# A change to a kernel

A Trainium2 kernel in raw Bass. Each change is traced through the code before it is run; then its result is given, and at the end why.

## The inputs

From the reference program:

~~~python
D_MODEL = 1024
BATCH = 1
SEQ = 256
DEPTH = 1
DEC_BATCH = 8
DEC_SEQ = 4
PAST_LEN = 1024
PAGE_SIZE = 128
MIX_W = D_MODEL
POOL_W = MIX_W // 2
POOL_WINDOWS = (2, 4, 8, 16)
N_POOL_GROUPS = 4
POOL_GW = POOL_W // N_POOL_GROUPS
POOL_STATE = 15
ATT_W = MIX_W - POOL_W
HEAD_DIM = 128
N_HEADS = ATT_W // HEAD_DIM
IDX_HEADS = 8
IDX_DIM = 64
TOPK_MAX = 256
ROPE_THETA = 10000.0
Q_BLOCK = 128
N_KEYS = 128
N_EXPERTS = N_KEYS * N_KEYS
PEER_HEADS = 8
PEER_TOPK = 16
PEER_QDIM = 256
PEER_HALF = PEER_QDIM // 2
PEER_BLOCK = 128
EPS = 1e-6
SPLIT_SIZES = (POOL_W, N_HEADS * HEAD_DIM, HEAD_DIM, HEAD_DIM, IDX_HEADS * IDX_DIM, IDX_DIM, IDX_HEADS)
IN_W = POOL_W + N_HEADS * HEAD_DIM + 2 * HEAD_DIM + IDX_HEADS * IDX_DIM + IDX_DIM + IDX_HEADS
kernel_name = "hybrid_pool_dsa_peer_step"
_drawn_inputs = setup_inputs
def setup_inputs(seed: int = 0) -> dict:
    key = jax.random.key(seed)
    ks = jax.random.split(key, 24)
    f32 = jnp.float32
    n_pages = PAST_LEN // PAGE_SIZE
    n_used = DEC_BATCH * n_pages
    n_pool = (n_used * 5 + 3) // 4
    nrm = lambda k, shape, s: jax.random.normal(k, shape, f32) * s
    perm = jax.random.permutation(ks[0], n_pool)[:n_used]
    return {
        "x_prompt": nrm(ks[1], (BATCH, SEQ, D_MODEL), 1.0),
        "x_sample": nrm(ks[2], (DEC_BATCH, DEC_SEQ, D_MODEL), 1.0),
        "cache_k": nrm(ks[3], (DEPTH, n_pool, PAGE_SIZE, HEAD_DIM), 1.0),
        "cache_v": nrm(ks[4], (DEPTH, n_pool, PAGE_SIZE, HEAD_DIM), 1.0),
        "cache_ik": nrm(ks[5], (DEPTH, n_pool, PAGE_SIZE, IDX_DIM), 1.0),
        "state_pool": nrm(ks[6], (DEPTH, DEC_BATCH, POOL_STATE, POOL_W), 1.0),
        "page_table": perm.reshape(DEC_BATCH, n_pages).astype(jnp.int32),
        "norm1_g": 1.0 + nrm(ks[7], (DEPTH, D_MODEL), 0.02),
        "w_in": nrm(ks[8], (DEPTH, D_MODEL, IN_W), D_MODEL ** -0.5),
        "q_norm_g": 1.0 + nrm(ks[9], (DEPTH, HEAD_DIM), 0.02),
        "k_norm_g": 1.0 + nrm(ks[10], (DEPTH, HEAD_DIM), 0.02),
        "w_pool": nrm(ks[11], (DEPTH, N_POOL_GROUPS, POOL_GW, POOL_GW), POOL_GW ** -0.5),
        "pool_scale": 1.0 + nrm(ks[12], (DEPTH, POOL_W), 0.1),
        "w_o": nrm(ks[13], (DEPTH, MIX_W, D_MODEL), MIX_W ** -0.5),
        "norm2_g": 1.0 + nrm(ks[14], (DEPTH, D_MODEL), 0.02),
        "w_pq": nrm(ks[15], (DEPTH, D_MODEL, PEER_HEADS * PEER_QDIM), D_MODEL ** -0.5),
        "sub_keys": nrm(ks[16], (DEPTH, PEER_HEADS, 2, N_KEYS, PEER_HALF), PEER_HALF ** -0.5),
        "expert_u": nrm(ks[17], (DEPTH, N_EXPERTS, D_MODEL), D_MODEL ** -0.5),
        "expert_v": nrm(ks[18], (DEPTH, N_EXPERTS, D_MODEL), 0.35),
    }
def setup_inputs(seed=0):
    import zlib
    import numpy as np
    out = dict(_drawn_inputs(seed))
    spreads = {}
    factors = {'q_norm_g': 5.968, 'norm2_g': 2.8}
    for name, (base, spread) in spreads.items():
        noise = np.random.default_rng([zlib.crc32(name.encode()), seed]).standard_normal(out[name].shape)
        drawn = base * np.exp(spread * noise) if base else spread * noise
        out[name] = __import__('jax').numpy.asarray(drawn.astype(out[name].dtype))
    for name, factor in factors.items():
        out[name] = (out[name] * factor).astype(out[name].dtype)
    return out
~~~

## The kernel

This version passes the check below. Parts that the changes do not touch are left out, as marked.

~~~python
from contextlib import ExitStack
import numpy as np
import concourse.bass as bass
from concourse import mybir
ALU = mybir.AluOpType
ACT = mybir.ActivationFunctionType
AX = mybir.AxisListType.X
F32 = mybir.dt.float32
F32R = mybir.dt.float32r
BF16 = mybir.dt.bfloat16
I32 = mybir.dt.int32
U32 = mybir.dt.uint32
P = 128
BANK = 512
# ... lines 15 to 19 left out
def shape_constants(SEQ, DB, DS, PAST, NH, HD, IH, ID, NST):
    NT = SEQ + DB * DS
# ... lines 22 to 47 left out
    causal_new = np.where(np.arange(DS)[None, :] <= (np.arange(DB * DS) % DS)[:, None], 0.0, NEG).astype(np.float32)
    fold = np.zeros((DB * DS, DB // 4, P), np.float32)
    own = np.zeros((P, DB // 4, DB), np.float32)
    for g in range(DB // 4):
        for j in range(4):
            for h in range(IH):
                for s in range(DS):
                    row = 32 * j + h * DS + s
                    fold[(4 * g + j) * DS + s, g, row] = 1.0
                    own[row, g, 4 * g + j] = 1.0
    iota = np.tile(np.arange(P, dtype=np.float32)[None], (P, 1))
    return dict(c_rope=rope, c_band=band, c_band_state=band_state, c_band_new=band_new, c_causal=causal,
                c_causal_new=causal_new, c_fold=fold, c_own=own, c_ident=np.eye(P, dtype=np.float32), c_iota=iota)
class Named(dict):
    def __init__(self, nc, ctx):
        self.nc, self.ctx = nc, ctx
    def __missing__(self, name):
        self[name] = self.ctx.enter_context(self.nc.semaphore(name))
        return self[name]
# ... lines 67 to 73 stand in the diff
    DS = k_sample.shape[2]
    D = x_t.shape[0] * x_t.shape[1]
    HD, PAGE = cache_kt.shape[2:]
    ID = cache_ikt.shape[2]
# ... lines 78 to 81 left out
    NH = (D - PW) // HD
    NK = keys_t.shape[2]
# ... lines 84 to 88 left out
    KC = D // P
    NS = DB * DS
    NT = SEQ + NS
    TILES = ((0, P), (P, P), (SEQ, NS))
# ... lines 93 to 106 left out
    psum = ctx.enter_context(nc.psum_tensor("psum", [P, 8, BANK], F32))
# ... lines 108 to 110 left out
    def at(name, off, shape, dt=F32):
        n = int(np.prod(shape[1:])) * (2 if dt == BF16 else 4)
        assert off * 4 + n <= WORDS * 4, (name, off, n, WORDS)
        high[0] = max(high[0], off * 4 + n)
        return nc.alloc_sbuf_tensor_at(name, shape, dt, offset=base + off * 4)
    cur = [0]
# ... lines 117 to 121 left out
    ident = take("ident", [P, P])
    iota16 = take("iota16", [P, P], BF16)
    gains = take("gains", [P, 2 * KC + NG])
    NU = NK
# ... lines 126 to 139 left out
    cur[0] = W0
# ... lines 141 to 143 left out
    band_state = take("band_state", [DB * NST, NG, NS])
    band_new = take("band_new", [NS, NG, NS])
# ... lines 146 to 154 left out
    assert cur[0] <= W0 + DB * NPG * HD <= W0 + 3 * KC * ZQ
    cur[0] = W0 + DB * NPG * HD
    SLICES = 4
# ... lines 158 to 163 stand in the diff
    prob_p = take("prob_p", [P, NH, SEQ])
    sr_s = at("sr_s", cur[0], [P, 4, NK])
    probT = take("probT", [P, NPG, P])
# ... lines 167 to 169 left out
    cur[0] = Z0
# ... lines 171 to 173 left out
    iqT = at("iqT", A1, [P, IH // 2, SEQ])
    ikT_p = at("ikT_p", A1 + IH // 2 * SEQ, [P, SEQ])
    sq2 = at("sq2", A1, [P, KC, NT])
    h2 = take("h2", [P, KC, NT])
    xT = take("xT", [P, KC, NT])
# ... lines 179 to 181 left out
    cur[0] = F0 + NK * NT
# ... lines 183 to 193 left out
    cur[0] = F0 + NK * NT + 8 * D
# ... lines 195 to 206 left out
    cur[0] = F0 + NK * NT + 10 * D
# ... lines 208 to 214 left out
    cur[0] = F0 + NK * NT + 10 * D + 2 * KC * NT
# ... lines 216 to 222 left out
    cur[0] = T0
# ... lines 224 to 228 left out
    cur[0] = Z0 + 2 * RSLOTS * NK
# ... lines 230 to 233 left out
    cur[0] = D0
# ... lines 235 to 238 left out
    cur[0] = F0
    RING = 4
    store = take("store", [P, NU, NT])
    w_raw = at("w_raw", cur[0], [P, RING, KC, P])
# ... lines 243 to 253 stand in the diff
    fab_ps = psum[:, 0, P:P + 2 * RH * TK].rearrange("p (c n) -> p c n", c=2)
    top_ps = psum[:, 0, 3 * P:3 * P + 3 * RH].rearrange("p (t h) -> p t h", t=3)
    sum_ps = psum[:, 0, 3 * P + 3 * RH:3 * P + 6 * RH].rearrange("p (t h) -> p t h", t=3)
# ... lines 257 to 263 stand in the diff
    def bc(ap, axis, n):
        a = ap.unsqueeze(axis)
# ... lines 266 to 272 stand in the diff
    K_POOL = DB * NPG - K_SP
    UNITS = ((0, 2), (0, 3), (0, 1), (1, 2), (1, 3), (1, 1), (0, 0), (1, 0))
    CHUNKS = (0, 2, 4, 6, 1, 3, 5, 7)
# ... lines 276 to 280 left out
    G_STEPS = NT // NB
    G_END = G_AT + G_STEPS
    LAST = 2 * NU
    assert G_AT % RING == 0 and G_END % RING == 0 and G_END <= NU - RING
    v_rows = expert_v.rearrange("a (n p) d -> (a n) p d", p=P)
    gain_loads = [(pages[0:1, :], page_table.rearrange("b n -> (b n)").unsqueeze(0)), (gains[:, :], gain_cols)]
    early_loads = [
        (rope[0:NS, 2, :], c_rope[SEQ:NT, :]), (rope[:, 0:2, :], c_rope[0:SEQ, :].rearrange("(t p) c -> p t c", p=P)),
# ... lines 289 to 298 left out
    def page_loads(eng, first, cache, dst, width, sem, pages_n):
        with eng.Fori(0, pages_n // 4) as i:
            pg = [eng.value_load(pages[0:1, bass.ds(4 * i + (first + u), 1)], min_val=0, max_val=NPOOL - 1)
                  for u in range(4)]
            for u in range(4):
                eng.dma_start(dst[:, bass.ds((4 * i + (first + u)) * width, width)],
                              cache[0, bass.ds(pg[u], 1), :, :].rearrange("a p d -> (a p) d")).then_inc(sem, 16)
    def ik_loads(eng, first, n, sem="ik_in"):
        page_loads(eng, first, cache_ikt, ikT[:].rearrange("p b k -> p (b k)"), PAGE, S[sem], n)
# ... lines 308 to 314 left out
    with nc.Block() as block:
        @block.sync
        def _(sp):
            for k in range(0, KC, 2):
                sp.dma_start(xT[:, k:k + 2, :], x_t[:, k:k + 2, :]).then_inc(S[f"x_in{k // 2}"], 16)
            sp.dma_start(ident[:], c_ident).then_inc(S["ident_in"], 16)
# ... lines 321 to 326 left out
            sp.dma_start(pool_sample[0, :, 0:NST - DS, :], state_pool[0, :, DS:NST, :]).then_inc(S["out_done"], 16)
# ... lines 328 to 371 left out
            sp.dma_start(pool_prompt[0, 0], z[P - NST:P, 1, 0:PW]).then_inc(S["rows_out"], 16)
# ... lines 373 to 384 left out
            def load_u(row, slot):
                sp.dma_start(w_raw[:, slot], expert_ut[bass.ds(row, 1)].rearrange("a p c j -> p (a c) j")
                             ).then_inc(w_in_ring[slot], 16)
            def load_v(row, slot):
                sp.dma_start(w_raw[:, slot].rearrange("p c j -> p (c j)"),
                             v_rows[bass.ds(row, 1)].rearrange("a p d -> (a p) d")).then_inc(w_in_ring[slot], 16)
# ... lines 391 to 395 left out
            for n in range(FRONT):
                sp.wait_ge(S["prod_done"], n + 1)
                load_u(n + RING, n % RING)
                if n % 3 == 1 and n < 9:
# ... lines 400 to 407 stand in the diff
                    load_u(RING * m + s, s)
            with sp.Fori(0, NU // RING) as m:
                for s in range(RING):
# ... lines 411 to 420 stand in the diff
                n = in_.shape[0]
                return pe.transpose(out, in_, ident[0:n, 0:n])
            pe.wait_ge(S["ones_set"], 1)
# ... lines 424 to 433 left out
            def z_prompt(i, first=0, last=KC):
                if i >= 4 and first == 0:
                    pe.wait_ge(S["zp_copied"], i - 3)
                for k in range(first, last):
# ... lines 438 to 440 left out
            for k in range(KC):
                pe.wait_ge(S["hT_ready"], k + 1)
                pe.wait_ge(S[f"w_in_in{k}"], 32)
                for j in range(4):
                    mm = pe.matmul(psum[32 * j:32 * j + 32, 0, 0:ZQ], hT[:, k, SEQ:NT],
                                   w_cols(j, k), start=(k == 0), stop=(k == KC - 1),
                                   tile_position=(0, 32 * j), skip_group_check=True)
# ... lines 448 to 453 left out
            def scores_s(g, q, keys, new, banks):
                for lo, w, bank in ((0, BANK, banks[0]), (BANK, BANK, banks[1]), (PAST, DS, banks[2])):
                    for j in range(4):
                        k = new(4 * g + j) if lo == PAST else keys(4 * g + j)[:, lo:lo + w]
                        mm = pe.matmul(psum[32 * j:32 * j + 32, bank, 0:w],
                                       q[:, 4 * g + j].rearrange("p h s -> p (h s)"), k, start=True, stop=True,
                                       skip_group_check=True, tile_position=(0, 32 * j))
# ... lines 461 to 472 left out
            tr(psum[:, 3, c0 + NH * n:c0 + (NH + 1) * n], z[0:n, 2, O_K:O_K + HD]).then_inc(S["heads_s_psum"], 1)
# ... lines 474 to 512 left out
            def prompt_idx(t):
# ... lines 514 to 516 left out
                for h in range(IH // 2):
                    for half in range(2):
                        rows = slice(ID * half, ID * (half + 1))
# ... lines 520 to 552 left out
            for g in range(NG):
# ... lines 554 to 557 left out
                pe.matmul(psum[:, bank, 0:REACH], z[:, 0, cols], band0[:, g, :], start=True, stop=False,
                          skip_group_check=True)
                pe.matmul(psum[:, bank, P:SEQ], z[:, 1, cols], band1[:, g, :], start=False, stop=True,
                          skip_group_check=True)
# ... lines 562 to 582 left out
            def wo_first(q):
                slice_in(q)
                for a in range(2):
                    c = CHUNKS[2 * q + a]
                    for k in range(4):
                        mm = pe.matmul(wo_bank(c), w_slice[:, q].rearrange("p (a k) j -> p a k j", a=2)[:, a, k, :],
                                       catT[:, k, 0:SEQ], start=(k == 0 and c % 2 == 0), stop=False,
                                       skip_group_check=True)
# ... lines 591 to 659 left out
            def sample_probs(g):
                pe.wait_ge(S["pnew_ready"], g + 1)
# ... lines 662 to 665 left out
                tr(psum[0:NS, 6 + g, P:2 * P], pnew[:, g, :]).then_inc(S["sT_psum"], 1)
            def sample_values(g):
                pe.wait_ge(S["v_in"], 16 * DB * NPG)
                pe.wait_ge(S["sT_copied"], g + 1)
                for n in range(-1, NPG):
                    for j in range(4):
                        rows = slice(32 * j, 32 * j + 32)
                        a, b = ((pnewT[:, g, rows], z[0:NS, 2, O_V:O_V + HD]) if n < 0 else
                                ((probT_s, probT)[g][:, n, rows], v_cache[:, 4 * g + j, n, :]))
                        mm = pe.matmul(psum[rows, 6 + g, 0:HD], a, b, start=(n < 0), stop=(n == NPG - 1),
                                       tile_position=(0, 32 * j), skip_group_check=True)
                mm.then_inc(S["ys_psum"], 1)
            def sample_heads():
                for g in range(2):
                    pe.wait_ge(S["ys_rows_copied"], g + 1)
                    tr(psum[:, 2 + g, 0:P], ys_rows[:, g, :]).then_inc(S["ysT_psum"], 1)
            def sample_wo():
                pe.wait_ge(S["w_o_in"], 16 * KC)
                pe.wait_ge(S["ys_copied"], 2)
                for k in range(KC):
                    for j in range(4):
                        mm = pe.matmul(psum[32 * j:32 * j + 32, 6, 0:2 * P], catT[:, k, SEQ:NT],
                                       w_o_sb[:, 4 * (k // 4) + j, :, k % 4, :], start=(k == 0), stop=(k == KC - 1),
                                       tile_position=(0, 32 * j), skip_group_check=True)
# ... lines 690 to 730 left out
            def rq_s(i):
# ... lines 732 to 735 left out
                for k in range(KC):
                    for j in range(4):
                        mm = pe.matmul(psum[32 * j:32 * j + 32, 6, 0:P], h2[:, k, SEQ:NT], w_slice[:, j, k, :],
                                       start=(k == 0), stop=(k == KC - 1), tile_position=(0, 32 * j),
                                       skip_group_check=True)
                mm.then_inc(S["rq_s_psum"], 1)
            def rq_s_t(i):
# ... lines 743 to 745 left out
                tr(psum[:, 7, 0:P], q_rows[:, i % 2, :]).then_inc(S["q_tr_psum"], 1)
            def rs_s(i):
                pe.wait_ge(S["q_tr_copied"], i + 1)
                for j in range(4):
                    mm = pe.matmul(psum[32 * i:32 * i + 32, 0, j * NK:(j + 1) * NK],
                                   q_tr[:, i % 2, 32 * j:32 * j + 32], keysT[:, 4 * i + j, :], start=True, stop=True,
                                   skip_group_check=True, tile_position=(0, 32 * i))
                mm.then_inc(S["rs_s_psum"], 1)
            def prod_u(s, n, free=True):
                pe.wait_ge(S["w_hi_ready"], n + 1)
                pe.wait_ge(S["w_lo_ready"], n + 1)
                if free:
                    pe.wait_ge(S["act_free"], n - 3)
                i = 0
                for c in range(KC):
                    for a, b in ((w_hi, h_hi), (w_hi, h_lo), (w_lo, h_hi)):
# ... lines 762 to 764 left out
                mm.then_inc(S["prod_done"], 1)
            def spread(s, k, free=True):
                pe.wait_ge(S["hot_ready"], k + 1)
                if free:
                    pe.wait_ge(S["g_done"], k - 1)
                for b in range(NB):
# ... lines 771 to 776 stand in the diff
                if n == 2:
                    pe.wait_ge(S["rs_copied"], 4)
                prod_u(n % RING, n, n >= RING)
                if n < 12 and n % 3 == 1:
                    rq_s(n // 3)
                if n < 12 and n % 3 == 2:
# ... lines 783 to 791 stand in the diff
                for a in range(3):
                    mm = tr(psum[0:m, SLOT_BANKS[t], a * P:(a + 1) * P],
                            slots[:, t, a].rearrange("p h k -> p (h k)")[:, 0:m])
                mm.then_inc(S["slots_psum"], 1)
            with pe.Fori(SLOTS_AT // RING, G_AT // RING) as m:
# ... lines 797 to 802 left out
            with pe.Fori(G_AT // RING + 1, G_END // RING) as m:
                for s in range(RING):
                    prod_u(s, RING * m + s)
                    spread(s, RING * m + (s - G_AT))
            with pe.Fori(G_END // RING, NU // RING) as m:
                for s in range(RING):
                    prod_u(s, RING * m + s)
            def prod_v(s, v, first=False, last=False):
                pe.wait_ge(S["w_hi_ready"], v + (NU + 1))
# ... lines 812 to 826 stand in the diff
                    mm.then_inc(S["prod_done"], 1)
            for s in range(RING):
                prod_v(s, s, first=(s == 0))
            with pe.Fori(1, NU // RING - 1) as m:
                for s in range(RING):
                    prod_v(s, RING * m + s)
            for s in range(RING):
                prod_v(s, NU - RING + s, last=(s == RING - 1))
        @block.scalar
        def _(act):
            def copy(out, in_):
                return act.activation(out, in_, ACT.Copy)
            for c in range(KC):
                act.wait_ge(S[f"x_in{c // 2}"], 16)
                act.activation(sq[:, c, :], xT[:, c, :], ACT.Square).then_inc(S["sq_ready"], 1)
# ... lines 842 to 849 left out
            def copy_z(i):
                t, j = UNITS[i]
                act.wait_ge(S["zp_done"], i + 1)
                copy(z[:, t, ZQ * j:ZQ * (j + 1)], psum[:, 4 + (i + 1) % 4, 0:ZQ]).then_inc(S["zp_copied"], 1)
# ... lines 854 to 857 left out
            def copy_heads(t):
# ... lines 859 to 864 left out
                copy(qkT[:, 0:NH, cols], psum[:, 0, :].rearrange("p (h t) -> p h t", h=NH)).then_inc(S["heads_copied"], 1)
# ... lines 866 to 880 left out
            copy(w_fold[:].rearrange("p a b -> p (a b)"), psum[:, 2, 0:2 * NS]).then_inc(S["w_fold_copied"], 1)
# ... lines 882 to 887 left out
            copy(score_s[:, PAST:KEYS], psum[0:NS, 2, 0:DS]).then_inc(S["score_s_copied"], 1)
# ... lines 889 to 892 left out
            def idx_relu(t):
                act.wait_ge(S["idx_psum"], t + 1)
                out = (rel_p0, rel_p1)[t][:].rearrange("p h k -> p (h k)")
                rows = (psum[:, 5:7, :], psum[:, 0:4, :])[t].rearrange("p a b -> p (a b)")
                act.activation(out, rows, ACT.Relu).then_inc(S["idx_relu"], 1)
# ... lines 898 to 901 left out
            for g in range(NG):
                act.wait_ge(S["pool_d_psum"], g + 1)
                copy(dT[:, g, :], psum[:, 4 + (g + 1) % 4, 0:NT]).then_inc(S["pool_d_copied"], 1)
# ... lines 905 to 936 left out
            for i, c in enumerate(CHUNKS):
                act.wait_ge(S["x1_prompt"], i + 1)
                act.activation(sq2[:, c, 0:SEQ], xT[:, c, 0:SEQ], ACT.Square).then_inc(S["sq2_ready"], 1)
            act.wait_ge(S["rstd2_half"], 1)
            act.activation(rstd_a[:, 0:SEQ], rstd_b[:, 0:SEQ], ACT.Sqrt).then_inc(S["rstd2_root"], 1)
            def copy_log(g):
# ... lines 943 to 945 left out
                copy(log_s[:, g, PAST:KEYS], psum[:, few, 0:DS]).then_inc(S["log_s_copied"], 1)
            def split_w(s, q, n, free=True):
                act.wait_ge(w_in_ring[s], 16 * q)
                if free:
                    act.wait_ge(S["prod_done"], n - 3)
                copy(w_hi[:, s], w_raw[:, s]).then_inc(S["w_hi_ready"], 1)
            def copy_q(r):
# ... lines 953 to 955 left out
                copy(q_ring[:, r % 2, :], psum[:, r % 2, 0:SEQ]).then_inc(S["rq_copied"], 1)
# ... lines 957 to 960 left out
            def copy_sT(g):
# ... lines 962 to 964 left out
                copy(pnewT[:, g, :], psum[0:NS, 6 + g, P:2 * P]).then_inc(S["sT_copied"], 1)
# ... lines 966 to 970 left out
            copy(h_hi[:, :, 0:SEQ], h2[:, :, 0:SEQ]).then_inc(S["h_hi_p"], 1)
# ... lines 972 to 988 left out
            for g in range(2):
                act.wait_ge(S["ys_psum"], g + 1)
                copy(ys_rows[:, g, :], psum[:, 6 + g, 0:HD]).then_inc(S["ys_rows_copied"], 1)
# ... lines 992 to 999 left out
            copy(wo_rows[:].rearrange("p a b -> p (a b)"), psum[:, 6, 0:2 * P]).then_inc(S["wo_rows_copied"], 1)
            act.wait_ge(S["x1_ready"], 1)
            act.activation(sq2[:, :, SEQ:NT], xT[:, :, SEQ:NT], ACT.Square).then_inc(S["sq2_s_ready"], 1)
# ... lines 1003 to 1007 left out
            copy(h_hi[:, :, SEQ:NT], h2[:, :, SEQ:NT]).then_inc(S["h_hi_s"], 1)
# ... lines 1009 to 1014 left out
            def ahead(m, s, free=True):
                n = RING * m + s
                act.wait_ge(S["prod_done"], n + 1)
                act.activation(store[:, bass.ds(n, 1)].rearrange("p a t -> p (a t)"), psum[:, 2 + s, 0:NT], ACT.Gelu
                               ).then_inc(S["act_free"], 1)
                next_w(s, m, n, free)
            def gated(m, s, done=NT):
                n = RING * m + s
                act.wait_ge(S["prod_done"], n + 1)
                a = act.activation(psum[:, 2 + s, 0:done], psum[:, 2 + s, 0:done], ACT.Gelu)
                if done < NT:
                    a = act.activation(store[:, n, done:NT], psum[:, 2 + s, done:NT], ACT.Gelu)
                a.then_inc(S["act_ready"], 1)
                next_w(s, m, n)
            for n in range(FRONT):
                ahead(n // RING, n % RING, n > 0)
                if n < 12 and n % 3 == 1:
# ... lines 1032 to 1035 left out
                    copy(q_rows[:, i % 2, :], psum[:, 6, 0:P]).then_inc(S["rq_s_copied"], 1)
                if n < 12 and n % 3 == 2:
                    i = n // 3
                    act.wait_ge(S["q_tr_psum"], i + 1)
# ... lines 1040 to 1045 stand in the diff
            with act.Fori(FRONT // RING, EXP_AT // RING) as m:
                for s in range(RING):
                    ahead(m, s)
            act.wait_ge(S["rexp_in"], 3)
# ... lines 1050 to 1054 left out
            with act.Fori(EXP_AT // RING, SLOTS_AT // RING) as m:
                for s in range(RING):
                    ahead(m, s)
            for t in range(3):
                act.wait_ge(S["slots_psum"], t + 1)
                if t < 2:
                    for i, dst in enumerate((iT, jT, wT)):
                        a = copy(dst[:, t * P:(t + 1) * P], psum[:, SLOT_BANKS[t], i * P:(i + 1) * P])
                else:
                    for j in range(4):
                        for i, dst in enumerate((iT, jT, wT)):
                            a = copy(dst[32 * j:32 * j + 32, SEQ:NT],
                                     psum[0:32, SLOT_BANKS[t], i * P + 32 * j:i * P + 32 * j + 32])
                a.then_inc(S["slots_copied"], 1)
            with act.Fori(SLOTS_AT // RING, G_AT // RING) as m:
                for s in range(RING):
                    ahead(m, s)
            for k in range(G_STEPS):
                gated((G_AT + k) // RING, k % RING, weighed(k))
            with act.Fori(G_END // RING, NU // RING - 1) as m:
                for s in range(RING):
                    gated(m, s)
# ... lines 1077 to 1083 stand in the diff
                if s >= 2:
                    act.wait_ge(S["g_done"], G_STEPS)
                    high_ag(s - 2, s - 2, False)
            act.wait_ge(S["act_free"], NU)
            for s in range(RING):
                high_ag((s + 2) % RING, s + 2, s >= 2)
                next_w(s, NU // RING, NU + s)
            with act.Fori(1, NU // RING - 1) as m:
                for s in range(RING):
                    high_ag((s + 2) % RING, RING * m + (s + 2))
                    next_w(s, m + NU // RING, RING * m + (NU + s))
            m = NU // RING - 1
            for s in range(RING):
                if s < 2:
                    high_ag((s + 2) % RING, RING * m + s + 2)
                if s < 1:
                    next_w(s, m + NU // RING, RING * m + NU + s)
        @block.gpsimd
        def _(pool):
# ... lines 1103 to 1115 left out
            for i, t in enumerate(ORDER):
# ... lines 1117 to 1135 left out
                if i == 0:
                    pool.wait_ge(S["idx_rope_done"], 1)
                    for g in range(2):
                        pool.tensor_tensor(fold_iw[:, g, :].rearrange("t (j h s) -> t j h s", j=4, s=DS),
                                           fold[:, g, :].rearrange("t (j h s) -> t j h s", j=4, s=DS),
                                           iw[0:NS, 2, :].unsqueeze(1).unsqueeze(3).to_broadcast([NS, 4, IH, DS]),
                                           ALU.mult).then_inc(S["fold_iw_ready"], 1)
            def k_loads(first, n):
                page_loads(pool, first, cache_kt, kT[:].rearrange("p b k -> p (b k)"), PAGE, S["k_in_pool"], n)
# ... lines 1145 to 1147 left out
            pool.tensor_tensor(diag0[:], bc(ident[:], 1, IH), bc(iw[:, 0, :], 2, P), ALU.mult
                               ).then_inc(S["diag_ready"], 1)
            pool.tensor_tensor(diag1[:], bc(ident[:], 1, IH), bc(iw[:, 1, :], 2, P), ALU.mult
# ... lines 1151 to 1153 left out
            def v_loads(first, n):
                page_loads(pool, first, cache_v, v_cache[:].rearrange("p b n d -> p (b n d)"), HD, S["v_in"], n)
            pool.wait_ge(S["pool_y_psum"], NG)
            v_loads(0, V_FIRST)
# ... lines 1158 to 1163 stand in the diff
                pool.wait_ge(S["w_hi_ready"], n + 1)
                pool.tensor_tensor(w_lo[:, s], w_raw[:, s], w_hi[:, s].bitcast(F32), ALU.subtract
                                   ).then_inc(S["w_lo_ready"], 1)
            low_w(0, 0)
            pool.wait_ge(S["h_hi_s"], 1)
            pool.tensor_tensor(h_lo[:, :, SEQ:NT], h2[:, :, SEQ:NT], h_hi[:, :, SEQ:NT].bitcast(F32), ALU.subtract
                               ).then_inc(S["h_lo_s"], 1)
            low_w(1, 1)
            low_w(2, 2)
            low_w(3, 3)
            with pool.Fori(1, LAST // RING) as m:
                for s in range(RING):
                    low_w(s, RING * m + s)
        @block.vector
        def _(dve):
            steps = [0]
            def settle(ins):
                steps[0] += 1
                ins.then_inc(S["dve_step"], 1)
                dve.wait_ge(S["dve_step"], steps[0])
            def inverse_mean(out, in_, n, half):
                settle(dve.tensor_scalar(out, in_, 1.0 / n, EPS, ALU.mult, ALU.add))
                dve.reciprocal(out, out).then_inc(half, 1)
            dve.wait_ge(S["ssq_done"], 1)
            inverse_mean(rstd_b[:, :], psum[:, 4, 0:NT], D, S["rstd_half"])
# ... lines 1189 to 1192 left out
            for c in range(KC):
                dve.scalar_tensor_tensor(hT[:, c, :], xT[:, c, :], gains[:, c:c + 1], rstd_a[:, :], ALU.mult,
                                         ALU.mult).then_inc(S["hT_ready"], 1)
            def rope_qk(i):
# ... lines 1197 to 1218 left out
                dve.tensor_tensor(x[:, :, 1], tmp[2], tmp[3], ALU.add).then_inc(S["rope_done"], 1)
# ... lines 1220 to 1231 left out
            def max_p(t):
                dve.wait_ge(S["log_p_psum"], t + 1)
                rows = (psum[:, 2, :].rearrange("p (h k) -> p h k", h=NH) if t == 0 else
# ... lines 1235 to 1260 left out
            def add_wo(i):
                c = CHUNKS[i]
                dve.wait_ge(S["wo_psum"], i + 1)
                dve.tensor_tensor(xT[:, c, 0:SEQ], xT[:, c, 0:SEQ], psum[:, 4 + c // 2, (c % 2) * SEQ:(c % 2 + 1) * SEQ],
                                  ALU.add).then_inc(S["x1_prompt"], 1)
# ... lines 1266 to 1286 left out
            dve.scalar_tensor_tensor(bias_s[:, PAST:KEYS], work_s[:, PAST:KEYS], NEG, causal_new[:, :], ALU.mult,
                                     ALU.add).then_inc(S["bias_s_ready"], 1)
# ... lines 1289 to 1297 left out
            for g in range(2):
# ... lines 1299 to 1301 left out
                dve.tensor_tensor(pnew[:, g, :].rearrange("p (b s) -> p b s", b=DB), bc(own[:, g, :], 2, DS),
                                  bc(log_s[:, g, PAST:KEYS], 1, DB), ALU.mult).then_inc(S["pnew_ready"], 1)
# ... lines 1304 to 1388 left out
            def hots(k):
                token = slice(NB * k, NB * (k + 1))
# ... lines 1391 to 1394 left out
                dve.tensor_tensor(eq_ps, bc(iota_ps, 1, NB), bc(iT[:, token], 2, NU), ALU.is_equal
# ... lines 1396 to 1398 left out
                dve.tensor_tensor(i_hot[:, k % 2], eq_ps, bc(wT[:, token], 2, NU), ALU.mult
                                  ).then_inc(S["hot_ready"], 1)
            def gate(s, n, steps, done=NT):
                dve.wait_ge(S["act_ready"], n - (G_AT - 1))
                dve.wait_ge(S["g_done"], steps)
                row = store[:, bass.ds(n, 1)].rearrange("p a t -> p (a t)")[:, 0:done]
                dve.tensor_tensor(row, psum[:, 2 + s, 0:done], row, ALU.mult).then_inc(S["act_free"], 1)
            def weigh(k):
                n = G_AT + k
# ... lines 1408 to 1414 stand in the diff
                dve.tensor_tensor(part[:, 0:n], g[:, 0:n], part[:, 0:n], ALU.mult).then_inc(S["g_done"], 1)
            hots(0)
            for k in range(G_STEPS):
                n = G_AT + k
                if k + 1 < G_STEPS:
# ... lines 1420 to 1423 left out
            gate(RING - 1, G_END - 1, G_STEPS)
            with dve.Fori(G_END // RING, NU // RING - 1) as m:
                for s in range(RING):
                    gate(s, RING * m + s, G_STEPS)
            def low_ag(s, v, free=True):
# ... lines 1429 to 1437 stand in the diff
                    low_ag(s - 2, s - 2, False)
            for s in range(2, RING):
                low_ag(s, s)
# ... lines 1441 to 1451 stand in the diff
    import concourse.bacc as bacc
    from concourse.bass_utils import run_bass_kernel_spmd
    nc = bacc.Bacc("TRN2", target_bir_lowering=False, num_devices=1)
    a = {n: np.ascontiguousarray(inputs[n]) for n in _INS}
    SEQ, D = inputs["x_prompt"].shape[1:]
    DB, DS, _ = inputs["x_sample"].shape
    _, _, PAGE, HD = inputs["cache_k"].shape
    ID = inputs["cache_ik"].shape[3]
    NST, PW = a["state_pool"].shape[2:]
    NH = (D - PW) // HD
    IH = (inputs["w_in"].shape[2] - PW - NH * HD - 2 * HD - ID) // (ID + 1)
    PAST = a["page_table"].shape[1] * PAGE
    KC = D // P
    def cols(w):
        return np.ascontiguousarray(w.reshape(KC, P, -1, P).transpose(2, 1, 0, 3))
    def per_part(g):
        return g.reshape(-1, P).T
    x = np.concatenate([inputs["x_prompt"].reshape(SEQ, D), inputs["x_sample"].reshape(DB * DS, D)])
    a["x_t"] = np.ascontiguousarray(x.reshape(SEQ + DB * DS, KC, P).transpose(2, 1, 0))
    a["cache_kt"] = np.ascontiguousarray(inputs["cache_k"].transpose(0, 1, 3, 2))
    a["cache_ikt"] = np.ascontiguousarray(inputs["cache_ik"].transpose(0, 1, 3, 2))
    a["gain_cols"] = np.ascontiguousarray(np.concatenate(
        [per_part(inputs["norm1_g"]), per_part(inputs["norm2_g"]), per_part(inputs["pool_scale"])], axis=1))
    heads = np.concatenate([np.tile(inputs["q_norm_g"], (NH, 1)), inputs["k_norm_g"]])
    a["head_gains"] = np.ascontiguousarray(np.tile(heads[None], (P, 1, 1)))
    pairs = np.stack([cols(inputs["w_o"][0])[list(pair)] for pair in ((0, 2), (4, 6), (1, 3), (5, 7))])
    a["w_o_half"] = np.ascontiguousarray(np.concatenate(
        [pairs[:, :, :, 4 * h:4 * h + 4].transpose(0, 2, 1, 3, 4) for h in range(2)]).reshape(8, P, KC, P))
    w_in = inputs["w_in"][0]
    a["w_in_blocks"] = np.ascontiguousarray(np.roll(w_in.reshape(KC, P, 4, -1), -1, axis=2))
    a["w_pq_cols"] = cols(inputs["w_pq"][0])
    keys = inputs["sub_keys"][0]
# ... lines 1484 to 1490 stand in the diff
    args = {n: nc.dram_tensor(n, v.shape, mybir.dt.from_np(v.dtype), kind="ExternalInput").ap() for n, v in a.items()}
    for n, shape in outs:
# ... lines 1493 to 1497 stand in the diff
~~~

## The check

Each version is built for the chip and then run in the instruction-level simulator with its race detector on. The run must end, and the outputs must be finite and agree with the reference within bounds. A version can fail by a data race, a semaphore race, a deadlock, NaN or inf, wrong values, a read of memory that it has not written, or a refusal by the build. The simulator fills memory that was never written with NaN and refuses most reads of bytes that still belong to an earlier tile.

## Change 1, to the kernel above

~~~diff
--- before.py
+++ after.py
@@ -67,7 +67,7 @@
 def hybrid_kernel(nc, x_t, cache_kt, cache_v, cache_ikt, state_pool, page_table, gain_cols, head_gains,
                   w_in_blocks, w_pool, w_o_half, w_pq_cols, keys_t, expert_ut, expert_v, c_rope, c_band, c_band_state, c_band_new, c_causal, c_causal_new,
                   c_fold, c_own, c_ident, c_iota,
-                  y_t, k_prompt, v_prompt, ik_prompt, pool_prompt,
+                  y_rows, y_rows_s, k_prompt, v_prompt, ik_prompt, pool_prompt,
                   k_sample, v_sample, ik_sample, pool_sample):
     DB, NPG = page_table.shape
     SEQ = k_prompt.shape[2]
@@ -158,6 +158,8 @@
     EARLY = 1
     assert cur[0] + (EARLY + 1) * KC * P <= W0 + 3 * KC * ZQ
     diag1 = at("diag1", cur[0] + EARLY * KC * P, [P, IH, P])
+    x_rows = at("x_rows", cur[0], [P, 2, D])
+    x_rows_s = at("x_rows_s", cur[0] + 2 * D, [P, 2 * P])
     w_slice = take("w_slice", [P, SLICES, KC, P])
     rwork = at("rwork", cur[0], [P, 2, 4, NK])
     probT_s = at("probT_s", cur[0], [P, NPG, P])
@@ -243,11 +245,13 @@
     w_lo = take("w_lo", [P, RING, KC, P], F32R)
     w_hi = take("w_hi", [P, RING, KC, P], F32R)
     NB = 4
-    ag_hi = at("ag_hi", cur[0], [P, RING, NT], F32R)
-    ag_lo = at("ag_lo", cur[0] + RING * NT, [P, 2, NT], F32R)
+    ag_hi = at("ag_hi", cur[0], [P, RING, SEQ], F32R)
+    ag_lo = at("ag_lo", cur[0] + RING * SEQ, [P, 2, SEQ], F32R)
+    ag_s = at("ag_s", cur[0] + (RING + 2) * SEQ, [P, 2, NS])
     j_hot = take("j_hot", [P, 2, NB, P])
     i_hot = take("i_hot", [P, 2, NB, NU])
-    x_res = at("x_res", cur[0], [P, KC, NT])
+    x_res = at("x_res", cur[0], [P, 2, D])
+    x_res_s = at("x_res_s", cur[0] + 2 * D, [P, 2 * P])
     h_hi = take("h_hi", [P, KC, NT], F32R)
     h_lo = take("h_lo", [P, KC, NT], F32R)
     iota_ps = psum[:, 0, 0:P]
@@ -257,7 +261,8 @@
     sib_ps = psum[:, 1, 0:RSLOTS * TK].rearrange("p (r a) -> p r a", a=TK)
     fab_int = psum[:, 1, RSLOTS * TK:RSLOTS * TK + 2 * RH * TK].bitcast(U32).rearrange("p (c n) -> p c n", c=2)
     eq_ps = psum[:, 1, :].rearrange("p (b i) -> p b i", b=NB)
-    x1_save = nc.dram_tensor("x1_save", [P, KC, NT], F32, kind="Internal").ap()
+    x1_save = nc.dram_tensor("x1_save", [P, 2, D], F32, kind="Internal").ap()
+    x1_save_s = nc.dram_tensor("x1_save_s", [P, 2 * P], F32, kind="Internal").ap()
     S = Named(nc, ctx)
     w_slice_in = [ctx.enter_context(nc.semaphore(f"w_slice_in{i}")) for i in range(SLICES)]
     w_in_ring = [ctx.enter_context(nc.semaphore(f"w_in_ring{i}")) for i in range(RING)]
@@ -266,7 +271,9 @@
         shape = list(a.shape)
         shape[axis] = n
         return a.to_broadcast(shape)
-    FRONT = 16
+    FRONT = 24
+    X_ROWS_AT = (13, 15, 17, 19, 21)
+    Y_ORDER = ((0, 0), (0, 1), (1, 0), (1, 1))
     SPAN = (P, SEQ)
     W_IK = (24, 24, 16)
     K_SP = 44
@@ -400,8 +407,10 @@
                     q = Q_SAMPLE + SLICES * (n // 3 + 1)
                     for i in range(SLICES):
                         load_slice(q + i)
-                if n == 11:
-                    sp.dma_start(x1_save, xT[:]).then_inc(S["x1_saved"], 16)
+                if n == FRONT - 1:
+                    sp.wait_ge(S["x_rows_copied"], len(X_ROWS_AT))
+                    sp.dma_start(x1_save, x_rows[:]).then_inc(S["x1_saved"], 16)
+                    sp.dma_start(x1_save_s, x_rows_s[:]).then_inc(S["x1_saved"], 16)
             with sp.Fori(FRONT // RING + 1, NU // RING) as m:
                 for s in range(RING):
                     sp.wait_ge(S["prod_done"], RING * m + (s - RING + 1))
@@ -411,10 +420,14 @@
                     sp.wait_ge(S["prod_done"], RING * m + (NU + s - RING + 1))
                     load_v(RING * m + s, s)
             sp.dma_start(x_res[:], x1_save).then_inc(S["x_res_in"], 16)
-            for c in range(0, KC, 2):
-                sp.wait_ge(S["y_added"], c + 2)
-                sp.dma_start(y_t[:, c:c + 2, :], x_res[:, c:c + 2, :]).then_inc(S["out_done"], 16)
-            sp.wait_ge(S["out_done"], 16 * (1 + KC // 2))
+            sp.dma_start(x_res_s[:], x1_save_s).then_inc(S["x_res_in"], 16)
+            sp.wait_ge(S["y_added"], 1)
+            sp.dma_start(y_rows_s, x_res_s[:]).then_inc(S["out_done"], 16)
+            for i, (t, h) in enumerate(Y_ORDER):
+                sp.wait_ge(S["y_added"], i + 2)
+                sp.dma_start(y_rows[:, t, BANK * h:BANK * (h + 1)], x_res[:, t, BANK * h:BANK * (h + 1)]
+                             ).then_inc(S["out_done"], 16)
+            sp.wait_ge(S["out_done"], 16 * (2 + len(Y_ORDER)))
         @block.tensor
         def _(pe):
             def tr(out, in_):
@@ -771,6 +784,18 @@
                     mm = pe.matmul(psum[:, 6 + s % 2, b * NU:(b + 1) * NU], j_hot[:, s % 2, b, :],
                                    i_hot[:, s % 2, b, :], start=True, stop=True, skip_group_check=True)
                 mm.then_inc(S["g_psum"], 1)
+            def x1_rows(i):
+                if i >= 2:
+                    pe.wait_ge(S["x_rows_copied"], i - 1)
+                for q in range(4):
+                    if i < 4:
+                        mm = tr(psum[:, 6 + i % 2, q * P:(q + 1) * P], xT[:, 4 * (i % 2) + q, (i // 2) * P:(i // 2 + 1) * P])
+                        continue
+                    for a in range(2):
+                        mm = pe.matmul(psum[32 * q:32 * q + 32, 6, a * P:(a + 1) * P], xT[:, 2 * q + a, SEQ:NT],
+                                       ident[:, :], start=True, stop=True, tile_position=(0, 32 * q),
+                                       skip_group_check=True)
+                mm.then_inc(S["x_rows_psum"], 1)
             pe.wait_ge(S["h_lo_p"], 1)
             pe.wait_ge(S["h_lo_s"], 1)
             for n in range(FRONT):
@@ -783,9 +808,12 @@
                     rq_s_t(n // 3)
                 if 3 <= n < 13 and n % 3 == 0:
                     rs_s(n // 3 - 1)
+                if n in X_ROWS_AT:
+                    x1_rows(X_ROWS_AT.index(n))
             with pe.Fori(FRONT // RING, SLOTS_AT // RING) as m:
                 for s in range(RING):
                     prod_u(s, RING * m + s)
+            pe.wait_ge(S["x_rows_copied"], len(X_ROWS_AT))
             for t in range(3):
                 pe.wait_ge(S["slots_ready"], t + 1)
                 m = P if t < 2 else 2 * TK
@@ -812,15 +840,22 @@
                 pe.wait_ge(S["w_lo_ready"], v + (NU + 1))
                 pe.wait_ge(S["ag_hi_ready"], v + 1)
                 pe.wait_ge(S["ag_lo_ready"], v + 1)
-                for c in range(KC):
-                    if first and c == 0:
-                        pe.wait_ge(S["g_done"], G_STEPS)
-                    if first and c >= 4:
-                        pe.wait_ge(S["act_free"], NU + (c - 7))
-                    i = 0
-                    for a, b in ((w_hi, ag_hi[:, s, :]), (w_hi, ag_lo[:, s % 2, :]), (w_lo, ag_hi[:, s, :])):
-                        mm = pe.matmul(psum[:, (c + 6) % 8, 0:NT], a[:, s, c, :], b, start=(first and i == 0), stop=(last and i == 2), skip_group_check=True)
-                        i += 1
+                if first:
+                    pe.wait_ge(S["g_done"], G_STEPS)
+                    pe.wait_ge(S["act_free"], NU - 3)
+                for j in range(4):
+                    mm = pe.matmul(psum[32 * j:32 * j + 32, 2, 0:2 * P], ag_s[:, s % 2, :],
+                                   w_raw[:, s, 2 * j:2 * j + 2, :].rearrange("p c d -> p (c d)"), start=first,
+                                   stop=last, tile_position=(0, 32 * j), skip_group_check=True)
+                if last:
+                    mm.then_inc(S["y_psum"], 1)
+                for i, (t, h) in enumerate(Y_ORDER):
+                    tokens = slice(t * P, (t + 1) * P)
+                    parts = ((ag_hi[:, s, tokens], w_hi), (ag_hi[:, s, tokens], w_lo), (ag_lo[:, s % 2, tokens], w_hi))
+                    for k, (a, b) in enumerate(parts):
+                        mm = pe.matmul(psum[:, (i + 6) % 8, :], a,
+                                       b[:, s, 4 * h:4 * h + 4, :].rearrange("p c d -> p (c d)"),
+                                       start=(first and k == 0), stop=(last and k == 2), skip_group_check=True)
                     if last:
                         mm.then_inc(S["y_psum"], 1)
                 if not last:
@@ -1040,6 +1075,14 @@
                     if i >= 2:
                         act.wait_ge(S["rs_s_psum"], i - 1)
                     copy(q_tr[:, i % 2, :], psum[:, 7, 0:P]).then_inc(S["q_tr_copied"], 1)
+                if n in X_ROWS_AT:
+                    i = X_ROWS_AT.index(n)
+                    act.wait_ge(S["x_rows_psum"], i + 1)
+                    if i < 4:
+                        a = copy(x_rows[:, i // 2, BANK * (i % 2):BANK * (i % 2 + 1)], psum[:, 6 + i % 2, :])
+                    else:
+                        a = copy(x_rows_s[:, :], psum[:, 6, 0:2 * P])
+                    a.then_inc(S["x_rows_copied"], 1)
                 if n == 13:
                     act.wait_ge(S["rs_s_psum"], 4)
                     copy(sr_s[:].rearrange("p a b -> p (a b)"), psum[:, 0, :]).then_inc(S["sr_s_copied"], 1)
@@ -1077,7 +1120,7 @@
             def high_ag(s, v, free=True):
                 if free:
                     act.wait_ge(S["prod_done"], v + (NU - 3))
-                copy(ag_hi[:, s, :], store[:, bass.ds(v, 1)].rearrange("p a t -> p (a t)")
+                copy(ag_hi[:, s, :], store[:, bass.ds(v, 1)].rearrange("p a t -> p (a t)")[:, 0:SEQ]
                      ).then_inc(S["ag_hi_ready"], 1)
             for s in range(RING):
                 gated(NU // RING - 1, s)
@@ -1158,6 +1201,7 @@
             pool.wait_ge(S["log_p_psum"], 2)
             v_loads(V_FIRST, DB * NPG - V_FIRST)
             pool.wait_ge(S["h_hi_p"], 1)
+            pool.wait_ge(S["pnew_ready"], 2)
             pool.tensor_tensor(h_lo[:, :, 0:SEQ], h2[:, :, 0:SEQ], h_hi[:, :, 0:SEQ].bitcast(F32), ALU.subtract
                                ).then_inc(S["h_lo_p"], 1)
             def low_w(s, n):
@@ -1408,7 +1452,7 @@
                 dve.wait_ge(S["g_psum"], k + 1)
                 if k == 0:
                     dve.wait_ge(S["act_free"], n)
-                    dve.wait_ge(S["x1_saved"], 16)
+                    dve.wait_ge(S["x1_saved"], 32)
                 g = psum[:, 6 + k % 2, :].rearrange("p (b i) -> p i b", i=NU)
                 part = store[:, :, NB * k:NB * (k + 1)]
                 dve.tensor_copy(part[:, n:NU], g[:, n:NU])
@@ -1429,9 +1473,10 @@
                 dve.wait_ge(S["ag_hi_ready"], v + 1)
                 if free:
                     dve.wait_ge(S["prod_done"], v + (NU - 1))
-                dve.tensor_tensor(ag_lo[:, s % 2, :],
-                                  store[:, bass.ds(v, 1)].rearrange("p a t -> p (a t)"),
-                                  ag_hi[:, s, :].bitcast(F32), ALU.subtract).then_inc(S["ag_lo_ready"], 1)
+                row = store[:, bass.ds(v, 1)].rearrange("p a t -> p (a t)")
+                dve.tensor_copy(ag_s[:, s % 2, :], row[:, SEQ:NT])
+                dve.tensor_tensor(ag_lo[:, s % 2, :], row[:, 0:SEQ], ag_hi[:, s, :].bitcast(F32), ALU.subtract
+                                  ).then_inc(S["ag_lo_ready"], 1)
             for s in range(RING):
                 gate(s, NU - RING + s, G_STEPS)
                 if s >= 2:
@@ -1441,11 +1486,13 @@
             with dve.Fori(1, NU // RING) as m:
                 for s in range(RING):
                     low_ag(s, RING * m + s)
-            dve.wait_ge(S["x_res_in"], 16)
-            for c in range(KC):
-                dve.wait_ge(S["y_psum"], c + 1)
-                dve.tensor_tensor(x_res[:, c, :], x_res[:, c, :], psum[:, (c + 6) % 8, 0:NT], ALU.add
-                                  ).then_inc(S["y_added"], 1)
+            dve.wait_ge(S["x_res_in"], 32)
+            dve.wait_ge(S["y_psum"], 1)
+            dve.tensor_tensor(x_res_s[:, :], x_res_s[:, :], psum[:, 2, 0:2 * P], ALU.add).then_inc(S["y_added"], 1)
+            for i, (t, h) in enumerate(Y_ORDER):
+                dve.wait_ge(S["y_psum"], i + 2)
+                rows = x_res[:, t, BANK * h:BANK * (h + 1)]
+                dve.tensor_tensor(rows, rows, psum[:, (i + 6) % 8, :], ALU.add).then_inc(S["y_added"], 1)
     ctx.close()
 _INS = ["cache_v", "state_pool", "page_table", "w_pool", "expert_v"]
 def kernel(**inputs):
@@ -1484,7 +1531,7 @@
     a["keys_t"] = np.ascontiguousarray(keys.reshape(-1, keys.shape[2], HD).transpose(2, 0, 1))
     a["expert_ut"] = np.ascontiguousarray(inputs["expert_u"].reshape(-1, P, KC, P).transpose(0, 3, 2, 1))
     a.update(shape_constants(SEQ, DB, DS, PAST, (D - PW) // HD, HD, IH, ID, NST))
-    outs = [("y_t", (P, D // P, SEQ + DB * DS)),
+    outs = [("y_rows", (P, 2, D)), ("y_rows_s", (P, 2 * P)),
             ("k_prompt", (1, 1, SEQ, HD)), ("v_prompt", (1, 1, SEQ, HD)), ("ik_prompt", (1, 1, SEQ, ID)),
             ("pool_prompt", (1, 1, NST, PW)), ("k_sample", (1, DB, DS, HD)), ("v_sample", (1, DB, DS, HD)),
             ("ik_sample", (1, DB, DS, ID)), ("pool_sample", (1, DB, NST, PW))]
@@ -1493,5 +1540,6 @@
         args[n] = nc.dram_tensor(n, shape, F32, kind="ExternalOutput").ap()
     hybrid_kernel(nc, **args)
     r = run_bass_kernel_spmd(nc, [a], core_ids=[0])
-    y = np.ascontiguousarray(r.results[0]["y_t"].transpose(2, 1, 0)).reshape(SEQ + DB * DS, D)
-    return (y[:SEQ].reshape(1, SEQ, D), y[SEQ:].reshape(DB, DS, D)) + tuple(r.results[0][n] for n, _ in outs[1:])
+    y = np.ascontiguousarray(r.results[0]["y_rows"].transpose(1, 0, 2)).reshape(1, SEQ, D)
+    y_s = np.ascontiguousarray(r.results[0]["y_rows_s"].reshape(4, DB * DS, 2 * P).transpose(1, 0, 2))
+    return (y, y_s.reshape(DB, DS, D)) + tuple(r.results[0][n] for n, _ in outs[2:])
~~~

### Trace

1. The diff in order.
- Signature, `outs` and host: `y_t` becomes `y_rows` [128,2,1024] and `y_rows_s` [128,256].
- Layout: new `x_rows` and `x_rows_s` at `w_slice`'s start. `ag_hi` and `ag_lo` shrink to SEQ columns, and `ag_s` is new. `x_res` becomes [P,2,D] plus `x_res_s`. DRAM `x1_save_s` is new.
- Constants: `FRONT` 16→24, `X_ROWS_AT`, `Y_ORDER`.
- SP: the save moves to n=23; new reloads, stores and counts.
- PE: `x1_rows` in banks 6 and 7, a wait before the slot transposes, and `prod_v` with swapped operands into banks 6, 7, 0, 1 and 2.
- ACT: copies to `x_rows`; `high_ag` takes the prompt columns only.
- Pool: a wait on `pnew_ready`.
- DVE: `x1_saved` 32, an `ag_s` copy, a new final add.

2. `x1_rows` indices. For i=0..3 the input is `xT[:, 4 * (i % 2) + q, (i // 2) * P:...]`, written to bank 6+i%2 at columns 128q. i=0 gives tokens 0..127, d 0..511; i=3 gives tokens 128..255, d 512..1023. ACT stores to `x_rows[:, i // 2, BANK * (i % 2):...]`, which agrees. For i=4, rows 32q+token hold d=256q+128a+column. The second `start=True` in a quadrant clears bits, not data, as the Trainium skill states for PSUM, and columns 0..127 are already final. The values are right.

3. Do banks 6 and 7 still hold earlier work at n=13? `rq_s(3)` writes bank 6 at n=10 and `rq_s_t(3)` bank 7 at n=11. `rs_s(3)` at n=12 waits `q_tr_copied` 4, so bank 7 has been read. ACT's `copy(q_rows...)` of bank 6 precedes that `q_tr` copy on its queue. Reuse: i=2 waits `x_rows_copied` 1, i=3 waits 2, i=4 waits 3. The slot transposes wait 5, which covers the last read of bank 6. Closed.

4. Can the front stall? ACT at n=13 waits `x_rows_psum` 1 after `ahead(13)`, and PE supplies it after `prod_u(13)`, which needs `act_free` 10. At n=21 PE needs `x_rows_copied` 3, given at n=17. SP at n=23 waits `x_rows_copied` 5, given at n=21. PE's n=23 needs slot 3 holding row 23, issued at SP's n=19. No cycle.

5. `FRONT`=24 seams. SP's front loads rows 4..27, and the loop starts at m=7, row 28, waiting `prod_done` 25; row 24, the slot's former user, is then done. PE and ACT loops start at m=6. `EXP_AT` and `SLOTS_AT` are left out, so emptiness of `Fori(6, EXP_AT // 4)` cannot be decided.

6. `x_rows` bytes. `w_slice` holds 4·1024 words; `x_rows` takes 2048 and `x_rows_s` 256, reaching into slot 2. The last reader is `rq_s(3)` at n=10. Could a slice load come later? Loads are at n=1, 4 and 7 (`n < 9`), all consumed by n=10. ACT writes only after `x_rows_psum`, which comes from a later PE matmul, and the skill says matmuls complete in program order. The overwrite of `w_slice` is ordered.

7. Can anything overwrite `x_rows` before its DMA ends? The only printed wait on `x1_saved` is in `weigh(0)`, before the whole-store writes. ACT's `ahead` writes store row n at F0+288n before that. `x_rows` sits at W0+8192; if W0 were equal to F0 this would be row 28, and rows 28 on would race with the save. The values of W0, F0 and `G_AT` are left out. The assertion gives only `G_AT` ≤ 52 (G_STEPS=72). The distance needed is about 52·288−8192=6784 words between F0 and W0. The deciding lines are absent; this remains the main risk, without printed evidence of overlap.

8. `xT` is now read until n=21 rather than by a DMA from n=11. That DMA had to be complete only by `weigh(0)`, so the printed waits already left `xT` live past this point. `weigh(0)` now waits 32, whose DMAs follow `x_rows_copied` 5, after every transpose. Closed.

9. `ag` layout. `ag_hi` 1024, `ag_lo` 512, `ag_s` 64: 1600 words, within `j_hot` plus `i_hot` of 2048. Writers follow `g_done` 72 through `high_ag`, and DVE's writes follow `ag_hi_ready`. `x_res` 2048 plus `x_res_s` 256 is 2304 = KC·NT, exactly the old size. Its load follows `load_v(127)`'s wait on `prod_done` NU+124, after all use of `h_hi`.

10. `ag_s` ordering. The copy carries no increment; the `tensor_tensor` after it on DVE increments `ag_lo_ready`. Is that enough? The skill says VectorE is strict FIFO, and a pipeline flush separates its ops, so the later op's completion covers the copy. Reuse at v waits `prod_done` v+NU−1, meaning product v−2 is done. The v=0 and v=1 calls are the first uses. The source row was finished by the gate or weigh behind the `ag_hi_ready` chain.

11. `w_raw` in `prod_v`. PE reads it after `w_hi_ready` v+NU+1, which follows ACT's ring wait. SP reloads a slot only at `prod_done` NU+v−3, counted on the last matmul of v−4, which is after the sample matmuls. Closed.

12. `prod_v` shapes and banks. Prompt: stationary [128,128], moving [128,512], output one bank exactly. The three parts are hi·hi, hi·lo and lo·hi. Only k=0 of the first unit starts, so nothing clears a live group. Sample: four 32-column tiles, 256 columns, fp32, each in its own quadrant of bank 2. `act_free` 125 means unit 124, the last on bank 2, is gated. Banks 0, 1, 6 and 7 are finished at `g_done` 72, since `hots(71)` precedes `weigh(71)`. Closed.

13. The tail. `y_psum` rises to 1 for the sample and 2..5 for the prompt; DVE waits 1, then i+2. DVE reads bank 2 while PE writes other banks. `x_res_in` waits the full 32. SP waits `y_added` 1, then i+2. `out_done` is 16·6: pool, sample and four prompt stores. The host unpacks 4×32×256 to token-major d=256j+c, and prompt rows by (t,p). Values agree.

14. Pool's new wait on `pnew_ready` 2: DVE produces it from sample logits, and the printed pool work needed before it (page loads) is already issued. `h_lo_s` needs the sample chain anyway. No cycle is visible.

15. Weighing: ordering, banks, counts and unpacking all close. The riskiest new access is the save DMA's read of `x_rows`, ordered by `x_rows_copied` before it and by `dve.wait_ge(S["x1_saved"], 32)` after it. Only an unseen overlap with early store rows or a routing buffer could make a race. The forecast is a pass, with a data race as the alternative.

Verdict before the run: it passes the check (chance of passing: 68 in 100).

### Result

The version read memory that it had not written, or went out of bounds.

~~~text
RuntimeError: Attempt to read data for sbuf tensor w_raw_139 (id: 96) accessed memory that's potentially conflicting with
  - w_lo_140 (line 115, 
~~~

## Trying a fix

The message reports a read of `w_raw_139` (id 96) meeting bytes of `w_lo_140`; line 115, the allocation inside `at`, belongs to `w_lo_140`, and the text is cut after it. `w_raw = at("w_raw", cur[0], ...)` does not advance `cur[0]`, so the next line's `take("w_lo", ...)` likely gets the same address; both hold 4096 words. `low_w` subtracts in place and raises `w_lo_ready`. The change's sample matmuls in `prod_v` read `w_raw[:, s, ...]` after waiting `w_lo_ready` for v+NU+1, when the slot holds only the remainder. Step 11 checked the reload but not this alias. The repair must supply the whole weight: accumulate `ag_s` against `w_hi` and `w_lo`, read as F32. A separate `w_lo` would need 4096 more words. No other printed read of `w_raw` follows `low_w`.

~~~diff
--- before.py
+++ after.py
@@ -844,8 +844,10 @@
                     pe.wait_ge(S["g_done"], G_STEPS)
                     pe.wait_ge(S["act_free"], NU - 3)
-                for j in range(4):
-                    mm = pe.matmul(psum[32 * j:32 * j + 32, 2, 0:2 * P], ag_s[:, s % 2, :],
-                                   w_raw[:, s, 2 * j:2 * j + 2, :].rearrange("p c d -> p (c d)"), start=first,
-                                   stop=last, tile_position=(0, 32 * j), skip_group_check=True)
+                for k, w in enumerate((w_hi, w_lo)):
+                    for j in range(4):
+                        mm = pe.matmul(psum[32 * j:32 * j + 32, 2, 0:2 * P], ag_s[:, s % 2, :],
+                                       w[:, s, 2 * j:2 * j + 2, :].bitcast(F32).rearrange("p c d -> p (c d)"),
+                                       start=(first and k == 0), stop=(last and k == 1),
+                                       tile_position=(0, 32 * j), skip_group_check=True)
                 if last:
                     mm.then_inc(S["y_psum"], 1)
~~~

Both halves are ready under the existing waits and stay until `prod_done`, so no count or space changes. Each quadrant of bank 2 starts once, on the first `w_hi` product, and the last `w_lo` product carries `y_psum`. Their sum restores the weight to within the rounding of `w_lo`. The risks are the F32 view of F32R tensors in a matmul and a fault in the tail that the first stop hid; both look small. Chance of passing: 84 in 100.

The patched version passed the check.

The run confirms that the sample rows come out right when built from `w_hi` and `w_lo`; it does not show the F32 view of F32R data on a chip, where the patched version was not run. The patch cures the fault and adds no wait. It gives up the single product with the whole weight: each unit now issues eight sample matmuls in place of four. That `take` gives `w_lo` the address of `w_raw` rests on left-out lines.

## Why change 1 failed

The rule that a read may not meet bytes belonging to another tensor comes from the check; the alias comes from the code. Before the change, the printed readers of `w_raw` were ACT's `copy(w_hi[:, s], w_raw[:, s])` and the in-place subtraction, and PE's products took `w_hi` and `w_lo`.

A chip (not run) would be harmed: the sample rows would be multiplied by the small remainder of each `expert_v` row, giving wrong values without an error.

The trace in hindsight. Step 11 went wrong. It says of `w_raw` that "PE reads it after `w_hi_ready` v+NU+1, which follows ACT's ring wait" and then "Closed". It checked only the DMA that fills the slot and the DMA that refills it, and left out Pool, the third party that writes those bytes. Step 9 added up overlays at other offsets but not this one. Step 15's "ordering, banks, counts and unpacking all close" falls with it.

Step 7's possible race was a question, not a finding; the patched version left those addresses and waits alone, and the race detector raised nothing.

To carry over. When a change adds a new reader of a staging buffer, find every tensor whose bytes overlap it, and check whether a write through any of them can have replaced the contents by the time of the new read.
